# A change to a kernel

A Trainium2 kernel in raw Bass. Each change is traced through the code before it is run; then its result is given, and at the end why.

## The inputs

From the reference program:

~~~python
D_MODEL = 1024
BATCH = 1
SEQ = 512
DEPTH = 1
MLSTM_HEADS = 4
MLSTM_HEAD_DIM = D_MODEL // 8
MLSTM_WIDTH = MLSTM_HEADS * MLSTM_HEAD_DIM
HGRN_HEADS = 4
HGRN_HEAD_DIM = D_MODEL // 8
HGRN_WIDTH = HGRN_HEADS * HGRN_HEAD_DIM
MIX_WIDTH = MLSTM_WIDTH + HGRN_WIDTH
CONV_WIDTH = 4
MLSTM_CHUNK = 64
HGRN_CHUNK = 16
D_FF = ((8 * D_MODEL // 3 + 255) // 256) * 256
FFN_RESIDUAL_WEIGHT = 0.5
EPS = 1e-6
N_MOD = 9
M_NEG = -1e30
PROJ_SPLITS = [MLSTM_WIDTH, MLSTM_WIDTH, MLSTM_WIDTH, MLSTM_WIDTH, 2 * MLSTM_HEADS,
               HGRN_WIDTH, HGRN_WIDTH, HGRN_WIDTH, HGRN_WIDTH]
PROJ_WIDTH = sum(PROJ_SPLITS)
PROJ_IDX = list(np.cumsum(PROJ_SPLITS)[:-1])
DEPTH_2 = 2
N_MIXERS = 2
D_FF_2 = 4 * D_MODEL
NORM_EPS = 1e-6
GLA_HEADS = 4
GLA_DK = D_MODEL // 2 // GLA_HEADS
GLA_DV = D_MODEL // GLA_HEADS
GLA_GATE_RANK = 16
GLA_TAU = 16.0
GLA_CHUNK = 64
GLA_IN = 2 * GLA_HEADS * GLA_DK + 2 * D_MODEL + GLA_GATE_RANK
DIFF_HEADS = 8
DIFF_DV = 2 * DIFF_DH
Q_BLOCK = 128
def setup_inputs(seed=0):
    out = dict(first_inputs(seed))
    for name, value in second_inputs(seed + 1).items():
        if name != "x":
            out[name + "_2"] = value
    return out
def setup_inputs(seed=0):
    import zlib
    import numpy as np
    out = dict(_drawn_inputs(seed))
    spreads = {}
    factors = {'ffn1_pre_g': 4.922,
     'ffn1_post_g': 6.568,
     'mix_pre_g': 2.886,
     'mix_post_g': 3.35,
     'mlstm_conv_b': 64.0,
     'mlstm_norm_g': 20.392,
     'hgrn_lb_logits': 2.69,
     'hgrn_norm_g': 4.793,
     'ffn2_pre_g': 5.425,
     'ffn2_post_g': 7.495,
     'gla_b_a_2': 4.99,
     'gla_b_r_2': 8.0,
     'gla_norm_g_2': 5.782,
     'diff_lambda_2': 2.817,
     'diff_subln_g_2': 6.263}
    for name, (base, spread) in spreads.items():
        noise = np.random.default_rng([zlib.crc32(name.encode()), seed]).standard_normal(out[name].shape)
        drawn = base * np.exp(spread * noise) if base else spread * noise
        out[name] = __import__('jax').numpy.asarray(drawn.astype(out[name].dtype))
    for name, factor in factors.items():
        out[name] = (out[name] * factor).astype(out[name].dtype)
    return out
~~~

## The kernel

This version passes the check below. Parts that the changes do not touch are left out, as marked.

~~~python
import math
from collections import deque
from contextlib import ExitStack
import numpy as np
import concourse.bass as bass
from concourse import mybir
S = 512
D = 1024
NT = D // 128
EPS = 1e-6
NRAW = 6
NW = 4
# ... lines 13 to 50 left out
    at, out = 0, {}
# ... lines 52 to 83 left out
        self.make, self.sem, self.count, self.at, self.emptied = make, {}, {}, {}, {}
# ... lines 85 to 87 left out
    def up(self, kind, *key, bank=None):
        if kind not in self.sem:
            self.sem[kind] = self.make("s_" + kind)
        n = self.count[kind] = self.count.get(kind, 0) + 1
        if self.rehearsal:
            assert (kind, key) not in self.at, (kind, key)
            self.at[kind, key] = n
            if bank is not None:
                self.emptied[bank] = (kind, key)
        assert self.at[kind, key] == n, (kind, key)
        return self.sem[kind], 1
    def on(self, kind, *key):
        if self.rehearsal:
            return None, 1
        return self.sem[kind], self.at[kind, key]
class Banks:
# ... lines 104 to 107 left out
        self.turn, self.before = deque(range(len(self.tiles))), {}
    def take(self, key, hold):
        b = self.turn.popleft()
        if not hold:
            self.turn.append(b)
        before, self.before[b], self.of[key] = self.before.get(b), key, b
        return self.tiles[b], before
    def let_go(self, key):
        self.turn.append(self.of[key])
    def at(self, *key):
        return self.tiles[self.of.get(key, 0)]
# ... lines 119 to 124 left out
    def wait_ge(self, sem, value):
        if sem is None:
            return
        if self.seen.get(sem.name, 0) < value:
            self.seen[sem.name] = value
            self.engine.wait_ge(sem, value)
# ... lines 131 to 147 left out
def plan(k, dram):
# ... lines 149 to 153 left out
    def add(name, tag, width=1024):
        add_units(name, tag, 0, dram[name].shape[0], width)
    for b, n in (("ffn1", 3), ("mix", 0), ("ffn2", 3)):
# ... lines 157 to 190 left out
    k.home, k.before, at = [], [], 0
# ... lines 192 to 209 left out
        self.k, self.e, self.w, self.sig, self.u, self.ahead = k, e, Once(e), k.sig, 0, deque()
# ... lines 211 to 214 left out
class Pe(Engine):
    def bank(self, *key, hold=False):
        tile, before = self.k.banks.take(key, hold)
        if before is not None and not self.sig.rehearsal:
            self.w.wait_ge(*self.sig.on(self.sig.emptied[before][0], *self.sig.emptied[before][1]))
        return tile
    def linear(self, tag, x, order=range(8), kts=None, hold=False):
        w, sig, e, k = self.w, self.sig, self.e, self.k
        xh, xl, lo, st = x
        u = self.count(tag)
        out = self.bank("u", u, hold=hold)
# ... lines 226 to 233 left out
        slot, at = k.home[u]
# ... lines 235 to 241 left out
    def quadrants(self, tag, st):
# ... lines 243 to 247 left out
        for kt in range(NT):
            q = kt % 4
            w.wait_ge(*self.sig.on("yfull", st, kt))
# ... lines 251 to 254 left out
        w, sig = self.w, self.sig
# ... lines 256 to 269 left out
        w, sig, e, k = self.w, self.sig, self.e, self.k
        xh, xl, lo, st = x
# ... lines 272 to 304 left out
        k, w, sig = self.k, self.w, self.sig
# ... lines 306 to 312 left out
    def half_spread(self, st, t, key=None):
# ... lines 314 to 321 left out
        w, sig, e, k = self.w, self.sig, self.e, self.k
        xh, xl, lo, st = x
# ... lines 324 to 349 left out
        w, sig, e, k = self.w, self.sig, self.e, self.k
        xh, xl, lo, st = x
# ... lines 352 to 368 left out
        w, sig, e, k = self.w, self.sig, self.e, self.k
        xh, xl, lo, st = x
# ... lines 371 to 404 left out
    def shift_rows(self, p):
        w, sig, k = self.w, self.sig, self.k
        out = k.banks.at("shift", p % 2) if p > 1 else self.bank("shift", p % 2, hold=True)
# ... lines 408 to 411 left out
            q = kt % 4
            mm = self.e.matmul(out[32 * q:32 * q + 32, 0:256], k.sil[:, kt:kt + 1].to_broadcast([128, 32]),
                               k.first_shift[p][:, 256 * kt:256 * kt + 256], start=kt < 4, stop=kt >= 4)
        mm.then_inc(*sig.up("rows", "shift", p))
    def shift_turned(self, p):
        k = self.k
        out = k.banks.at("shift", p % 2)
        self.w.wait_ge(*self.sig.on("rowcp", "shift", p))
        for t in range(2):
            mm = self.e.matmul(out[:, 256 + 128 * t:384 + 128 * t], k.first_shift[p][:, 128 * t:128 * t + 128],
                               k.cst[:, QUAD_C:QUAD_C + 1].to_broadcast([128, 128]), start=True, stop=True)
        mm.then_inc(*self.sig.up("spread", "shift", p))
    def warm_early(self, n):
        out, before = self.k.banks.next()
        if before is not None and not self.sig.rehearsal:
            self.w.wait_ge(*self.sig.on(self.sig.emptied[before][0], *self.sig.emptied[before][1]))
        for _ in range(n):
            self.e.matmul(out[:, 0:256], self.k.ones, self.k.cst[:, 0:256], start=True, stop=True)
    def warm_cold(self, n):
        out, _ = self.k.banks.next()
        self.w.wait_ge(*self.sig.on("bias1", "ones"))
        for _ in range(n):
            self.e.matmul(out[:, 0:256], self.k.tm(7)[:, 0:128], self.k.tm(7)[:, 0:256], start=True, stop=True)
    def warm(self, n, wide=S):
        out, before = self.k.banks.next()
        self.w.wait_ge(self.k.s_cst, 16)
        if before is not None and not self.sig.rehearsal:
            self.w.wait_ge(*self.sig.on(self.sig.emptied[before][0], *self.sig.emptied[before][1]))
        for _ in range(n):
            self.e.matmul(out[:, 0:wide], self.k.ones, self.k.cst[:, 0:wide], start=True, stop=True)
    def column(self, out, col, sq, first, last, js=range(4)):
        for j in js:
            for p in (0, 32, 64, 96):
                mm = self.e.matmul(out[p:p + 32, col + j:col + j + 1], sq[:, 128 * j + p:128 * j + p + 32], self.k.one,
                                   start=first and j == js[0], stop=last and j == js[-1])
        return mm
    def wide_column(self, out, sq, first, last):
        for j in range(4):
            for p in (0, 32, 64, 96):
                mm = self.e.matmul(out[p:p + 32, 128 * j:128 * j + 32], sq[:, 128 * j + p:128 * j + p + 32],
                                   self.k.ones[:, 0:32], start=first and j == 0, stop=last and j == 3)
        return mm
    def rows(self, key, tiles):
        k = self.k
        out = self.bank("rows", *key)
        for q, t in enumerate(tiles):
            mm = self.e.matmul(out[32 * q:32 * q + 32, :], k.ones[:, 0:32], k.tm(t)[:, 0:S], start=True, stop=True)
        mm.then_inc(*self.sig.up("rows", *key))
    def turned_rows(self, key, tile, sel, bank, hold=False):
        n = sel.shape[-1]
        self.w.wait_ge(*self.sig.on("rowcp", *key))
        out = self.bank(*bank, hold=hold)
        for j in range(4):
            for p in (0, 32, 64, 96):
                mm = self.e.matmul(out[p:p + 32, n * j:n * j + n], tile[:, 128 * j + p:128 * j + p + 32], sel,
                                   start=True, stop=True)
        mm.then_inc(*self.sig.up("hcol", *key))
    def first_totals(self):
        k, w, sig = self.k, self.w, self.sig
        out = self.bank("S", "start")
        for n in range(4):
            w.wait_ge(*sig.on("sq", "start", n))
            self.wide_column(out, k.tm(n), n == 0, False)
        w.wait_ge(*sig.on("dsum", "start", 4))
        self.wide_column(out, k.tm(4), False, False)
        w.wait_ge(*sig.on("dsum", "start", 6))
        self.wide_column(out, k.tm(6), False, True).then_inc(*sig.up("tot", "start"))
    def bridge(self, st):
        w, sig, k = self.w, self.sig, self.k
        out, hz, cz = self.bank("S", st), self.bank("hz", st), self.bank("cz", st)
        w.wait_ge(*sig.on("sqadd", st, 6))
        self.wide_column(out, k.tm(4), True, False)
        w.wait_ge(*sig.on("dsum", st, 6))
        self.wide_column(hz, k.tm(0), True, False)
        w.wait_ge(*sig.on("czadd", st, 6))
        self.wide_column(cz, k.tm(6), True, False)
        w.wait_ge(*sig.on("sq", st, 7))
        self.wide_column(out, k.tm(5), False, True).then_inc(*sig.up("tot", st))
        w.wait_ge(*sig.on("hz", st, 7))
        self.wide_column(hz, k.tm(1), False, True).then_inc(*sig.up("tot", "hz", st))
# ... lines 492 to 502 stand in the diff
        for j in range(4):
            mm = e.transpose(out[:, 128 * j:128 * j + 128],
                             cols[:, col + step * j:col + step * j + 1].to_broadcast([128, 128]), k.ident)
        mm.then_inc(*self.sig.up("spread", *key))
    def root(self, st, warm=2):
        if warm:
            self.warm(warm)
        self.w.wait_ge(*self.sig.on("rrow", st))
        self.spread(("R", st), self.k.rs, 0)
        if warm:
            self.warm(warm)
    def ffn(self, st, counts, gated):
        k = self.k
        y = (k.yhi, k.ylo, "ylo", (st,))
        def up(g):
            tag, n = f"{st}_up{g}", counts[g] * (2 if gated else 1)
            done = 0
            if g == 0:
                done = 4 if gated else 3
                if not gated:
                    self.first_units([tag] * 3, y, "yhi", {"mlp0": "gla", "mlp1": "diff"}[st])
                elif st == "ffn1":
                    self.first_four(tag, y, "yhi")
                    for i in range(2):
                        k.banks.let_go(("shift", i))
                else:
                    self.four([tag] * 4, y, "yhi", 3, 2)
            for _ in range(done, n):
                self.linear(tag, y)
        def down(g):
            a = (k.ahi[st][g % 2], k.alo[st][g % 2], "alo", (st, g))
            last = not gated and g == len(counts) - 1
            for n in range(NT - HALVED[st] if last else NT):
                self.linear(f"{st}_dn{g}", a, kts=counts[g])
            if last:
                self.last_units(st, f"{st}_dn{g}", lambda kt: (a[0][:, kt, :], a[1][:, kt, :]), ("alo", st, g), HALVED[st])
        up(0)
        for g in range(1, len(counts)):
            up(g)
            down(g - 1)
        down(len(counts) - 1)
        if gated:
            self.bridge(st)
    def first_four(self, tag, x, hi):
        w, sig, e, k = self.w, self.sig, self.e, self.k
        xh, xl, lo, st = x
        us = [self.count(tag) for _ in range(4)]
        outs = [self.bank("u", u) for u in us]
        def high(kt, i):
            w.wait_ge(*sig.on(hi, *st, kt))
            w.wait_ge(*sig.on("whi", us[i]))
            c = slice(128 * kt, 128 * kt + 128)
            e.matmul(outs[i], k.whi[:, k.home[us[i]][0], c], xh[:, kt, :], start=kt == 0, stop=False)
            w.wait_ge(*sig.on("wlo", us[i]))
            e.matmul(outs[i], k.wlo[:, k.home[us[i]][0], c], xh[:, kt, :], start=False, stop=False)
        def low(kt, i):
            w.wait_ge(*sig.on(lo, *st, kt))
            mm = e.matmul(outs[i], k.whi[:, k.home[us[i]][0], 128 * kt:128 * kt + 128], xl[:, kt, :], start=False,
                          stop=kt == NT - 1)
            if kt == NT - 1:
                mm.then_inc(*sig.up("lin", us[i]))
        for n, step in enumerate(FIRST_STEPS):
            if n == 1:
                self.shift_rows(1)
                self.shift_turned(1)
            if n == 2:
                self.warm_early(3)
            for m, (i, a, b) in enumerate(step):
                if (n, m) == (3, 0):
                    self.shift_rows(2)
                if (n, m) == (3, 2):
                    self.shift_turned(2)
                if (n, m) == (4, 2):
                    self.shift_rows(3)
                if (n, m) == (5, 2):
                    self.shift_turned(3)
                for kt in range(a, b):
                    high(kt, i)
                    for at in range(max(kt - 1, 0), kt if kt < NT - 1 else NT):
                        low(at, i)
    def decay(self, st, q, kk, bg):
        w, sig, e, k = self.w, self.sig, self.e, self.k
# ... lines 585 to 632 left out
        w, sig, e, k = self.w, self.sig, self.e, self.k
# ... lines 634 to 636 left out
        at = 0
# ... lines 638 to 645 left out
    def mix(self):
        w, sig, e, k = self.w, self.sig, self.e, self.k
        y = (k.yhi, k.ylo, "ylo", ("mix",))
        self.four(["hq"] * 4, y, "yhi", 3, 2)
# ... lines 650 to 686 left out
        den = self.bank("rows", "den", hold=True)
# ... lines 688 to 722 left out
        self.turned_rows(("h",), k.tm(0)[:, 0:S], heads, ("hrow",), hold=True)
# ... lines 724 to 726 left out
        k.banks.let_go(("hrow",))
# ... lines 728 to 740 left out
        k.banks.let_go(("rows", "den"))
# ... lines 742 to 751 left out
        x = (k.yhi, k.ylo, "ylo", ("mixx",))
        order = [4, 5, 6, 7, 0, 1, 2, 3]
        self.pair(["wout", "wout"], x, "yhi", order, lambda kt: mlstm_spreads() if kt == 0 else None)
# ... lines 755 to 757 left out
    def gla(self):
        w, sig, e, k = self.w, self.sig, self.e, self.k
        y = (k.yhi, k.ylo, "ylo", ("gla",))
        self.four(["gq"] * 4, y, "yhi", 3, 2)
        self.quadrants("ga", "gla")
        first_key = self.linear("gk", y, hold=True)
# ... lines 764 to 772 left out
        k.banks.let_go(("u", first_key))
# ... lines 774 to 807 left out
        x = (k.yhi, k.ylo, "ylo", ("glax",))
        self.pair(["go", "go"], x, "yhi", hook=second)
        for _ in range(6 - HALVED["gla"]):
            self.linear("go", x)
        self.last_units("gla", "go", lambda kt: (k.yhi[:, kt, :], k.ylo[:, kt, :]), ("ylo", "glax"), HALVED["gla"])
    def diff(self):
        w, sig, e, k = self.w, self.sig, self.e, self.k
        y = (k.yhi, k.ylo, "ylo", ("diff",))
        self.first_units(["dqkv"] * 3, y, "yhi", "mlp0")
# ... lines 817 to 819 left out
        def part(n, kt):
# ... lines 821 to 823 left out
            if kt == 0:
                outs[u] = self.bank("u", u, hold=True)
            w.wait_ge(*sig.on("wlo", u))
            w.wait_ge(*sig.on("ylo", st, at))
            self.three(outs[u], u, kt, xh, xl, kt == 0, kt == last)
            if kt == last:
                k.banks.let_go(("u", u))
# ... lines 831 to 861 left out
        def values(s, h, i):
            out = self.bank("do", h, hold=True) if i == 0 else k.banks.at("do", h)
# ... lines 864 to 869 left out
            if i == 3:
                k.banks.let_go(("do", h))
        def norm_columns(h):
            g, n, end = k.dgroups[h]
            if n == 0:
                self.bank("drow", g, hold=True)
            w.wait_ge(*sig.on("hsq", "d", h))
            self.column(k.banks.at("drow", g), 4 * n, k.tm(2 + h % 2), True, True).then_inc(*sig.up("hcol", "d", h))
            if end and g != 2:
                k.banks.let_go(("drow", g))
# ... lines 880 to 883 left out
        for s in range(34):
# ... lines 885 to 904 left out
            if s == 32:
                k.banks.let_go(("drow", 2))
# ... lines 907 to 917 left out
        self.last_units("diff", "do", lambda kt: k.x_in("diffx", kt), ("ylo", "diffx"), HALVED["diff"])
    def program(self):
# ... lines 920 to 930 left out
        self.ffn("ffn2", FFN_GROUPS, True)
# ... lines 932 to 938 left out
class Act(Engine):
# ... lines 940 to 988 left out
    def last_units(self, st, g, tag, nx=None, v_shift=None):
        k, w, sig, e = self.k, self.w, self.sig, self.e
        first = NT - HALVED[st]
        us = [self.count(tag) for _ in range(first, NT)]
        self.prep_to(us[-1])
        def squared(n, t):
            w.wait_ge(*sig.on("acc", st, g, n, t))
            w.wait_ge(*sig.on("sqadd", st, n - 3, *((t,) if n - 3 >= first else ())))
            self.square("sq", (st, n, t), half_of(k.tm(5 + (n - 1) % 3)[:, 0:S], t), half_of(k.h[:, n, :], t))
        def root(t):
            c = slice(2 * t, 2 * t + 2)
            w.wait_ge(*sig.on("tot", st, t))
            e.activation(k.rs[:, c], k.banks.at("S", st)[:, c], k.ACT.Sqrt, bias=k.eps, scale=1.0 / D).then_inc(
                *sig.up("rsq", st, t, bank=("S", st) if t else None))
        def high(n, t):
            w.wait_ge(*sig.on("scaled", nx, n, t))
            w.wait_ge(*sig.on("mod", v_shift))
            e.activation(half_of(k.yhi[:, n, :], t), half_of(k.tm(n)[:, 0:S], t), k.ACT.Identity,
                         bias=k.mod[:, 8 * v_shift + n:8 * v_shift + n + 1]).then_inc(
                *sig.up("yhi", nx, n, *(() if t else (0,))))
        self.ready_root()
        if nx:
            self.prep_to(us[-1] + 1)
        for n in range(first, NT):
            squared(n, 0)
        root(0)
        if nx is None:
            for n in range(END_POOL):
                w.wait_ge(*sig.on("acc", st, g, n))
                e.activation(half_of(k.tm(n)[:, 0:S], 1), half_of(k.h[:, n, :], 1), k.ACT.Copy,
                             scale=k.pc("final_g_2", n)).then_inc(*sig.up("gained", n))
            for n in range(first, NT):
                squared(n, 1)
            root(1)
            w.wait_ge(*sig.on("spread", "R", st, 2))
            w.wait_ge(*sig.on("crow", 2))
            e.activation(k.crow[:, 0:256], k.banks.at("R", st, 2)[:, 256:512], k.ACT.Copy).then_inc(
                *sig.up("gained", "R", bank=("R", st, 2)))
            for n in range(END_POOL):
                w.wait_ge(*sig.on("ended", n))
                e.dma_start(half_of(k.out[n], 1), half_of(k.tm(n)[:, 0:S], 1)).then_inc(k.s_tile[n], 16)
            return
        squared(5, 1)
        self.prep_to(us[-1] + 2)
        high(0, 0)
        high(1, 0)
        squared(6, 1)
        self.prep_to(us[-1] + 3)
        for n in range(2, 5):
            high(n, 0)
        squared(7, 1)
        for n in range(5, 7):
            high(n, 0)
        root(1)
        high(7, 0)
        self.prep_to(us[-1] + 4)
        for n in range(NT):
            high(n, 1)
    def bridge_square(self, st, n, z):
        k, w, sig = self.k, self.w, self.sig
        if n == 7:
            self.ready_root()
        if n >= 2:
            w.wait_ge(*sig.on("sqadd", st, n - 1))
            w.wait_ge(*sig.on("czadd", st, n - 1))
        self.square("sq", (st, n), k.tm(4 if n == 0 else 5)[:, 0:S], z)
        w.wait_ge(*sig.on("coef", st + "z"))
        self.e.activation(k.tm(6 if n == 0 else 7)[:, 0:S], z, k.ACT.Square, scale=k.coef[:, 8 + n:9 + n]).then_inc(
            *sig.up("cz", st, n))
    def root(self, st):
        k = self.k
        self.w.wait_ge(*self.sig.on("tot", st))
        self.w.wait_ge(k.s_near, 16)
        self.e.activation(k.rs[:, 0:4], k.banks.at("S", st)[:, 0:S:128], k.ACT.Sqrt, bias=k.eps,
                          scale=1.0 / D).then_inc(*self.sig.up("rsq", st, bank=("S", st) if st != "start" else None))
    def rows_out(self, key, t):
        self.w.wait_ge(*self.sig.on("rows", *key))
        self.e.activation(self.k.tm(t)[:, 0:S], self.k.banks.at("rows", *key), self.k.ACT.Copy).then_inc(
            *self.sig.up("rowcp", *key, bank=("rows", *key)))
    def columns_root(self, kind, key, out, n, bank):
        k = self.k
        self.e.activation(out[:, 0:n], k.banks.at(*bank)[:, 0:n], k.ACT.Sqrt, bias=k.eps,
# ... lines 1071 to 1079 stand in the diff
        w.wait_ge(*sig.on("ssum", sums[:-1]))
        self.e.activation(k.rs[:, 4:8], k.rs[:, 8:12], k.ACT.Sqrt, bias=k.eps,
                          scale=1.0 / D).then_inc(*sig.up("rsq", sums))
# ... lines 1083 to 1095 stand in the diff
            w.wait_ge(*sig.on("rows", "shift", p))
            self.e.activation(k.first_shift[p][:, 0:256], k.banks.at("shift", p % 2)[:, 0:256], k.ACT.Copy).then_inc(
                *sig.up("rowcp", "shift", p))
        self.root("start")
        rows_out(0)
        for n in range(NT):
            if n in (0, 1):
                self.prep_to(n)
            if n == 2:
                rows_out(1)
            if n == 4:
                rows_out(2)
                self.prep_to(3)
            if n == 6:
                rows_out(3)
            w.wait_ge(*sig.on("scaled", "ffn1", n))
            w.wait_ge(*sig.on("mod0", n // 2))
            self.e.activation(k.yhi[:, n, :], k.tm(n)[:, 0:S], k.ACT.Identity,
                              bias=k.mod[:, n:n + 1]).then_inc(*sig.up("yhi", "ffn1", n))
            if n == 2:
                self.prep_to(2)
    def ffn(self, st, counts, gated):
        k, w, sig, e = self.k, self.w, self.sig, self.e
        fn = k.ACT.Silu if gated else k.ACT.Relu
        before = []
        def up(g):
            for i in range(counts[g]):
                tag, first = f"{st}_up{g}", (g, i) == (0, 0)
                if first:
                    self.four([tag] * 4)
                u = self.unit(tag)
                buf = k.tm(len(before) % 4)[:, 0:S]
                w.wait_ge(*sig.on("lin", u))
                if len(before) >= 4:
                    w.wait_ge(*sig.on("alo", *before[-4]))
                before.append((st, g, i))
                e.activation(buf, k.banks.at("u", u), fn).then_inc(*sig.up("hid", st, g, i, bank=("u", u)))
                if gated:
                    self.unit(tag)
                w.wait_ge(*sig.on("hid2", st, g, i))
                if g >= 2 and i == 0:
                    w.wait_ge(*sig.on("lin", k.last[f"{st}_dn{g - 2}"]))
                e.activation(k.ahi[st][g % 2][:, i, :], buf, k.ACT.Copy).then_inc(*sig.up("ahi", st, g, i))
        def down(g):
            for n in range(NT - HALVED[st] if not gated and g == 3 else NT):
                u = self.unit(f"{st}_dn{g}")
                if gated and g == 0:
                    w.wait_ge(*sig.on("lin", u))
                    e.activation(k.yac[st][:, n, :], k.banks.at("u", u), k.ACT.Copy).then_inc(
                        *sig.up("yac", st, n, bank=("u", u)))
                if g == len(counts) - 1:
                    if n == NT - 1:
                        self.prep_to(self.u + NW - 2)
                    w.wait_ge(*sig.on("acc", st, g, n))
                    if gated:
                        self.bridge_square(st, n, k.yac[st][:, n, :])
                    else:
                        self.square_end(st, n)
        up(0)
        for g in range(1, len(counts)):
            up(g)
            down(g - 1)
        down(len(counts) - 1)
    def to_y(self, st, n, src, *ready):
        self.w.wait_ge(*self.sig.on(*ready))
        hi, _ = self.k.x_in(st, n)
        self.e.activation(hi, d4(src) if len(hi.shape) == 3 else src, self.k.ACT.Copy).then_inc(
            *self.sig.up("yhi", st, n))
    def decay(self, st, bg):
        k, w, sig, e = self.k, self.w, self.sig, self.e
        bg()
        for n, hh in enumerate(k.levels[st]):
            for h in range(4):
                if hh < 16:
                    continue
                if hh == 16:
                    w.wait_ge(*sig.on("attd", st, h, n))
                    for p in (0, 32, 64, 96):
                        act = e.activation(k.attd[st][p:p + 32, h, :, p:p + 32], d4(k.near[:, h, :])[p:p + 32], k.ACT.Copy)
                    act.then_inc(*sig.up("atto", st, h, n))
# ... lines 1176 to 1195 left out
    def mix(self):
        k, w, sig, e, F = self.k, self.w, self.sig, self.e, self.k.ACT
# ... lines 1198 to 1213 left out
        for i in range(4):
# ... lines 1215 to 1217 left out
            if i == 0:
                w.wait_ge(*sig.on("gsel", "sum"))
                w.wait_ge(k.s_par, 16)
                e.activation(gts[0:8, 0:S], k.banks.at("mif")[0:8, :], F.Identity,
# ... lines 1222 to 1237 left out
        bank = k.banks.at("gsel")
# ... lines 1239 to 1339 left out
    def gla(self):
        k, w, sig, e, F = self.k, self.w, self.sig, self.e, self.k.ACT
# ... lines 1342 to 1353 left out
        for i in range(4):
            w.wait_ge(*sig.on("gz", i))
            e.activation(z[i], k.banks.at("gz", i), F.Identity, bias=k.pc("gla_b_a_2", i)).then_inc(
# ... lines 1357 to 1414 left out
        k, w, sig, e, F = self.k, self.w, self.sig, self.e, self.k.ACT
# ... lines 1416 to 1509 left out
    def program(self):
        k, w, sig, e = self.k, self.w, self.sig, self.e
# ... lines 1512 to 1523 left out
        self.prenorm("ffn2", "mixh", 6)
        self.ffn("ffn2", FFN_GROUPS, True)
# ... lines 1526 to 1534 left out
class Dve(Engine):
# ... lines 1536 to 1538 left out
    def prep_to(self, u):
        k, w, sig, e, ALU = self.k, self.w, self.sig, self.e, self.k.ALU
        place = k.place["lin", min(u, len(k.lin) - 1)]
        while self.pos <= place:
# ... lines 1543 to 1546 left out
            if kind == "lin":
# ... lines 1548 to 1554 left out
                e.tensor_tensor(k.wlo[:, home, at:at + width], raw[:, 0:width], k.f(k.whi[:, home, at:at + width]),
                                ALU.subtract).then_inc(*sig.up("wlo", what))
            else:
                self.ada(*what)
    def ada(self, v, n):
        k, w, sig = self.k, self.w, self.sig
        at = 8 * v + n
# ... lines 1562 to 1569 left out
        self.e.scalar_tensor_tensor(raw, raw, 1.0, k.crow[:, :], k.ALU.mult, k.ALU.mult,
                                    accum_out=k.mod[:, at:at + 1]).then_inc(*sig.up("ada", v, n))
    def need(self, v):
# ... lines 1573 to 1579 left out
        self.e.tensor_tensor(k.mod[:, 8 * v:8 * v + 8], k.mod[:, 8 * v:8 * v + 8], bias,
                             k.ALU.add).then_inc(*self.sig.up("mod", v))
# ... lines 1582 to 1605 left out
    def last_units(self, st, g, tag, v_gate, nx=None, pre=None, v_shift=None, v_scale=None):
        k, w, sig, e, ALU = self.k, self.w, self.sig, self.e, self.k.ALU
        A = k.coef[:, 0:8]
# ... lines 1609 to 1619 left out
        def scaled(n, t):
            w.wait_ge(*sig.on("spread", "R", st, t))
            if nx:
                w.wait_ge(*sig.on("coef", nx))
            e.scalar_tensor_tensor(half_of(k.tm(n)[:, 0:S], t), half_of(k.h[:, n, :], t),
                                   A[:, n:n + 1] if nx else k.pc("final_g_2", n), half_of(k.banks.at("R", st, t), t), ALU.mult,
                                   ALU.mult).then_inc(
                *sig.up("scaled" if nx else "final", *((nx,) if nx else ()), n, t,
                        bank=("R", st, t) if n == 7 else None))
        def low(n, t):
            key = (nx, n) if t else (nx, n, 0)
            w.wait_ge(*sig.on("yhi", *key))
            e.scalar_tensor_tensor(half_of(k.ylo[:, n, :], t), half_of(k.tm(n)[:, 0:S], t),
                                   k.mod[:, 8 * v_shift + n:8 * v_shift + n + 1], half_of(k.f(k.yhi[:, n, :]), t),
                                   ALU.add, ALU.subtract).then_inc(*sig.up("ylo", *key))
        for n in range(first, NT - 1):
            added(n, 0)
        if nx is None:
# ... lines 1638 to 1640 left out
            for n in range(6):
                scaled(n, 0)
            added(7, 1)
            for n in range(6, NT):
                scaled(n, 0)
            root(1)
            for n in range(END_POOL, NT):
                scaled(n, 1)
            return
        self.need(v_scale)
        w.wait_ge(*sig.on("mod", v_scale))
        e.scalar_tensor_tensor(A, k.mod[:, 8 * v_scale:8 * v_scale + 8], 1.0, pre, ALU.add,
                               ALU.mult).then_inc(*sig.up("coef", nx))
        self.need(v_shift)
# ... lines 1655 to 1658 left out
        scaled(0, 0)
        scaled(1, 0)
# ... lines 1661 to 1663 left out
        for n in range(2, 5):
            scaled(n, 0)
            low(n - 1, 0)
        added(7, 1)
        for n in range(5, 7):
            scaled(n, 0)
            low(n - 1, 0)
        root(1)
        scaled(7, 0)
# ... lines 1673 to 1675 left out
        scaled(0, 1)
        for n in range(1, NT):
            scaled(n, 1)
# ... lines 1679 to 1681 left out
    def first_norm(self, g):
        k, w, sig, e, ALU = self.k, self.w, self.sig, self.e, self.k.ALU
        A, one = k.coef[:, 0:8], k.coef[:, 8:16]
# ... lines 1685 to 1699 left out
        e.tensor_copy(k.rs[:, 8:12], k.banks.at("S", "start")[:, 0:S:128]).then_inc(
            *sig.up("ssum", "start", bank=("S", "start")))
        R = k.banks.at("R", "start")
        def low(n):
            w.wait_ge(*sig.on("yhi", "ffn1", n))
            e.scalar_tensor_tensor(k.ylo[:, n, :], k.tm(n)[:, 0:S], k.mod[:, n:n + 1], k.f(k.yhi[:, n, :]), ALU.add,
                                   ALU.subtract).then_inc(*sig.up("ylo", "ffn1", n))
        def shift(p):
            w.wait_ge(*sig.on("spread", "shift", p))
            e.tensor_tensor(k.mod[:, 2 * p:2 * p + 2], k.banks.at("shift", p % 2)[:, 256:S:128], k.pc("ada_b", 2 * p, 2),
                            ALU.add).then_inc(*sig.up("mod0", p, bank=("shift", p % 2) if p > 1 else None))
        for n in range(NT):
            w.wait_ge(*sig.on("bias1"))
            w.wait_ge(*sig.on("ada", 1, n))
            e.scalar_tensor_tensor(A[:, n:n + 1], k.mod[:, 8 + n:9 + n], one[:, n:n + 1], g[:, n:n + 1], ALU.add,
                                   ALU.mult).then_inc(*sig.up("coef", "ffn1", n))
            w.wait_ge(*sig.on("spread", "R", "start"))
            w.wait_ge(*sig.on("coef", "ffn1", n))
            e.scalar_tensor_tensor(k.tm(n)[:, 0:S], k.h[:, n, :], A[:, n:n + 1], R, ALU.mult, ALU.mult).then_inc(
                *sig.up("scaled", "ffn1", n, bank=("R", "start") if n == 7 else None))
            if n == 0:
                shift(0)
                self.prep_to(0)
                self.ada(1, 1)
                low(0)
            elif n == 1:
                self.prep_to(1)
                low(1)
                shift(1)
                self.ada(1, 2)
            else:
                if n + 1 < NT:
                    self.ada(1, n + 1)
                low(n)
                if n in (3, 5):
                    shift((n + 1) // 2)
                if n in (2, 4):
                    self.prep_to(2 if n == 2 else 3)
    def coefficients(self, st, g, v_gate, half):
        k = self.k
        self.need(v_gate)
        self.w.wait_ge(*self.sig.on("mod", v_gate))
        self.e.scalar_tensor_tensor(k.coef[:, 8:16], k.mod[:, 8 * v_gate:8 * v_gate + 8], half, g, k.ALU.mult,
                                    k.ALU.mult).then_inc(*self.sig.up("coef", st + "z"))
    def add(self, st, n, buf):
        k, w, sig = self.k, self.w, self.sig
        if n > 1:
            w.wait_ge(*sig.on("dsum", st, n - 1))
        self.e.tensor_tensor(k.tm(0)[:, 0:S], k.tm(0)[:, 0:S], buf, k.ALU.add).then_inc(*sig.up("dsum", st, n))
    def bridge_product(self, st, n, z):
        k, w, sig, e = self.k, self.w, self.sig, self.e
        if n >= 2:
            w.wait_ge(*sig.on("dsum", st, n - 1))
        w.wait_ge(*sig.on("coef", st + "z"))
        self.e.scalar_tensor_tensor(k.tm(0 if n == 0 else 1)[:, 0:S], z, k.coef[:, 8 + n:9 + n], k.h[:, n, :],
                                    k.ALU.mult, k.ALU.mult).then_inc(*sig.up("hz", st, n))
        if 0 < n < NT - 1:
            w.wait_ge(*sig.on("hz", st, n))
            self.add(st, n, k.tm(1)[:, 0:S])
    def bridge(self, st, nx, z, g, v_shift, v_scale):
        k, w, sig, e, ALU = self.k, self.w, self.sig, self.e, self.k.ALU
        A, C = k.coef[:, 0:8], k.coef[:, 8:16]
        r, r2, total, t = k.rs[:, 0:4], k.rs[:, 4:8], k.rs[:, 8:12], k.rs[:, 12:16]
        hz, cz = k.banks.at("hz", st)[:, 0:S:128], k.banks.at("cz", st)[:, 0:S:128]
        self.need(v_scale)
        w.wait_ge(*sig.on("mod", v_scale))
        e.scalar_tensor_tensor(A, k.mod[:, 8 * v_scale:8 * v_scale + 8], 1.0, g, ALU.add,
                               ALU.mult).then_inc(*sig.up("coef", nx))
        self.need(v_shift)
        self.root(st)
        w.wait_ge(*sig.on("rrow", st))
        e.tensor_tensor(r2, r, r, ALU.mult).then_inc(*sig.up("ssum", "step", st, 0))
        w.wait_ge(*sig.on("tot", "hz", st))
        e.tensor_tensor(t, hz, r, ALU.mult).then_inc(*sig.up("ssum", "step", st, 1, bank=("hz", st)))
        w.wait_ge(*sig.on("ssum", "step", st, 1))
        e.scalar_tensor_tensor(total, t, 2.0, total, ALU.mult, ALU.add).then_inc(*sig.up("ssum", "step", st, 2))
        w.wait_ge(*sig.on("tot", "cz", st))
        w.wait_ge(*sig.on("ssum", "step", st, 2))
        e.tensor_tensor(t, cz, r2, ALU.mult).then_inc(*sig.up("ssum", "step", st, 3, bank=("cz", st)))
        w.wait_ge(*sig.on("ssum", "step", st, 3))
        e.tensor_tensor(total, total, t, ALU.add).then_inc(*sig.up("ssum", "step", st, 4))
        w.wait_ge(*sig.on("ssum", "step", st, 4))
        e.tensor_scalar(total, total, 0.0, None, ALU.max).then_inc(*sig.up("ssum", st))
        R, R2 = k.banks.at("R", st), k.banks.at("R", st + "h")
# ... lines 1784 to 1799 stand in the diff
        w.wait_ge(*sig.on("post", st, 0))
        e.tensor_tensor(k.h[:, 0, :], k.h[:, 0, :], k.tm(0)[:, 0:S], ALU.add).then_inc(*sig.up("hv", st, 0))
        post(1)
        scaled(0)
        post(2)
        for n in range(1, NT):
            scaled(n)
            if n == 1:
                low(0)
                post(3)
                continue
            low(n - 1)
            if n == 2:
                self.prep_to(self.u + NW - 1)
            if n + 2 < NT:
                post(n + 2)
        low(7)
    def gated(self, st, g, n, u, v_gate, t=None):
        k, w = self.k, self.w
        self.need(v_gate)
        w.wait_ge(*self.sig.on("mod", v_gate))
        w.wait_ge(*self.sig.on("half" if t == 0 else "lin", u))
        h, y = k.h[:, n, :], k.banks.at("half" if t == 0 else "u", u)
        if t is not None:
            h, y = half_of(h, t), half_of(y, t)
        self.e.scalar_tensor_tensor(h, y, k.mod[:, 8 * v_gate + n:8 * v_gate + n + 1], h, k.ALU.mult, k.ALU.add).then_inc(
            *self.sig.up("acc", st, g, n, *(() if t is None else (t,)), bank=("half" if t == 0 else "u", u)))
    def ffn(self, st, counts, gated, v_gate, post_g=None):
        k, w, sig, e, ALU = self.k, self.w, self.sig, self.e, self.k.ALU
        at = 0
        def up(g):
            nonlocal at
            for i in range(counts[g]):
                tag, first = f"{st}_up{g}", (g, i) == (0, 0)
                if first:
                    self.four([tag] * 4)
                buf = k.tm(at % 4)[:, 0:S]
                at += 1
                u = self.unit(tag)
                if gated:
                    u = self.unit(tag)
                    w.wait_ge(*sig.on("lin", u))
                w.wait_ge(*sig.on("hid", st, g, i))
                e.tensor_tensor(buf, buf, k.banks.at("u", u) if gated else buf, ALU.mult).then_inc(
                    *sig.up("hid2", st, g, i, bank=("u", u) if gated else None))
                w.wait_ge(*sig.on("ahi", st, g, i))
                e.tensor_tensor(k.alo[st][g % 2][:, i, :], buf, k.f(k.ahi[st][g % 2][:, i, :]),
                                ALU.subtract).then_inc(*sig.up("alo", st, g, i))
        def down(g):
            for n in range(NT - HALVED[st] if not gated and g == 3 else NT):
                u = self.unit(f"{st}_dn{g}")
                if not gated:
                    if g:
                        w.wait_ge(*sig.on("acc", st, g - 1, n))
                    self.gated(st, g, n, u, v_gate)
                elif g:
                    if g == 1:
                        w.wait_ge(*sig.on("yac", st, n))
                    else:
                        w.wait_ge(*sig.on("acc", st, g - 1, n))
                    w.wait_ge(*sig.on("lin", u))
                    yac = k.yac[st][:, n, :]
                    if g == 2 and n == NT - 1:
                        self.prep_to(self.u + NW - 2)
                    e.tensor_tensor(yac, yac, k.banks.at("u", u), ALU.add).then_inc(
                        *sig.up("acc", st, g, n, bank=("u", u)))
                    if g == 2:
                        w.wait_ge(*sig.on("acc", st, g, n))
                        self.bridge_product(st, n, yac)
        up(0)
        for g in range(1, len(counts)):
            up(g)
            down(g - 1)
        if gated:
            self.coefficients(st, post_g, v_gate, 0.5)
        down(len(counts) - 1)
    def to_y(self, st, n, src):
        self.w.wait_ge(*self.sig.on("yhi", st, n))
        hi, lo = self.k.x_in(st, n)
        self.e.tensor_tensor(lo, d4(src) if len(hi.shape) == 3 else src, self.k.f(hi),
                             self.k.ALU.subtract).then_inc(*self.sig.up("ylo", st, n))
    def decay(self, st, q, kk, fd, forget, bg):
        k, w, sig, e, ALU = self.k, self.w, self.sig, self.e, self.k.ALU
# ... lines 1883 to 1919 left out
    def mix(self):
        k, w, sig, e, ALU = self.k, self.w, self.sig, self.e, self.k.ALU
# ... lines 1922 to 1925 left out
        e.tensor_tensor(lbc[:, 1, :], l0, lbc[:, 0, :], ALU.subtract).then_inc(*sig.up("lbd", 1))
        e.tensor_tensor(lbc[:, 2, :], l1, lbc[:, 0, :], ALU.subtract).then_inc(*sig.up("lbd", 2))
# ... lines 1928 to 1966 left out
        e.scalar_tensor_tensor(lf, k.banks.at("gsel")[0:4, :], 0.0, w1, ALU.min, ALU.subtract).then_inc(
# ... lines 1968 to 1973 left out
        e.tensor_tensor(gts, gts, bsum, ALU.subtract).then_inc(*sig.up("gate", 3))
# ... lines 1975 to 2079 left out
    def gla(self):
        k, w, sig, e, ALU = self.k, self.w, self.sig, self.e, self.k.ALU
# ... lines 2082 to 2092 left out
        for i in range(4):
            w.wait_ge(*sig.on("gl", i, 2))
            e.scalar_tensor_tensor(z[i], z[i], 0.0, l[i], ALU.min, ALU.subtract).then_inc(*sig.up("gls", i, 0))
# ... lines 2096 to 2150 left out
    def diff(self):
        k, w, sig, e, ALU = self.k, self.w, self.sig, self.e, self.k.ALU
# ... lines 2153 to 2161 left out
        e.tensor_scalar(kf, kf, MAGIC, None, ALU.subtract).then_inc(*sig.up("dang", 3))
# ... lines 2163 to 2192 left out
        e.tensor_tensor(k.lamb[:, 4:5], k.lamb[:, 3:4], k.lamb[:, 2:3], ALU.subtract).then_inc(
            *sig.up("dang", "lam", 4))
        w.wait_ge(*sig.on("dang", "lam", 4))
        e.tensor_scalar(k.lamb[:, 4:5], k.lamb[:, 4:5], LAMBDA_INIT, None, ALU.subtract).then_inc(
# ... lines 2197 to 2199 left out
        def variance(g):
            first = sum(k.dsizes[:g])
            last, n = first + k.dsizes[g] - 1, 4 * k.dsizes[g]
            sums = k.dsum[:, 4 * first:4 * first + n]
            w.wait_ge(*sig.on("dcm", 4 * last + 3, 1))
            e.scalar_tensor_tensor(sums, sums, EPS, sums, ALU.mult, ALU.mult).then_inc(*sig.up("deps", g))
            w.wait_ge(*sig.on("deps", g))
            w.wait_ge(*sig.on("hcol", "d", last))
            e.scalar_tensor_tensor(k.hs[g][:, 0:n], k.banks.at("drow", g)[:, 0:n], 1 / 128, sums, ALU.mult,
# ... lines 2209 to 2267 left out
    def program(self):
        k, w, sig, e, pc = self.k, self.w, self.sig, self.e, self.k.pc
# ... lines 2270 to 2273 left out
        self.bridge("mix", "ffn2", k.mix_out, pc("ffn2_pre_g", 0, 8), 6, 7)
        self.ffn("ffn2", FFN_GROUPS, True, 8, pc("ffn2_post_g", 0, 8))
        self.bridge("ffn2", "gla", lambda n: k.yac["ffn2"][:, n, :], pc("norm_g_2", 0, 8), 9, 10)
# ... lines 2277 to 2284 left out
class Pool(Engine):
    def squares(self, st):
        k, w, sig, ALU = self.k, self.w, self.sig, self.k.ALU
# ... lines 2288 to 2303 left out
        k, w, sig, ALU = self.k, self.w, self.sig, self.k.ALU
# ... lines 2305 to 2309 left out
                self.e.tensor_tensor(acc, acc, k.tm(total + 1)[:, 0:S], ALU.add).then_inc(*sig.up(kind + "add", st, n))
# ... lines 2311 to 2314 left out
        k, w, sig = self.k, self.w, self.sig
# ... lines 2316 to 2335 left out
    def program(self):
        k, w, sig, e, ALU = self.k, self.w, self.sig, self.e, self.k.ALU
        self.bridge("ffn1")
        w.wait_ge(*sig.on("ylo", "mix", 0))
# ... lines 2340 to 2353 left out
        self.bridge("ffn2")
        w.wait_ge(*sig.on("ylo", "gla", 0))
# ... lines 2356 to 2378 left out
class Sp(Engine):
    def program(self):
        k, w, sig, e = self.k, self.w, self.sig, self.e
# ... lines 2382 to 2395 left out
        for n, (kind, what) in enumerate(k.stream):
# ... lines 2397 to 2414 left out
            if what == k.first["dqkv"] + NW - 1:
                w.wait_ge(*sig.on("ylo", "diff", 0))
# ... lines 2417 to 2423 left out
def build_program(nc, dram, out):
# ... lines 2425 to 2430 left out
    with ExitStack() as ctx:
# ... lines 2432 to 2436 left out
        k.yhi = sb("yhi", [128, NT, S], f32r)
        k.ylo = sb("ylo", [128, NT, S], f32r)
# ... lines 2439 to 2444 left out
        k.mod = sb("mod", [128, 168])
# ... lines 2446 to 2452 left out
        k.tm = lambda i: tmps[:, i, :]
# ... lines 2454 to 2456 left out
        k.banks = Banks([ctx.enter_context(nc.psum_tensor(f"bank{i}", [128, S], fp32))[:, :] for i in range(8)])
# ... lines 2458 to 2485 left out
        hidden("ffn2", FFN_GROUPS)
# ... lines 2487 to 2518 left out
        k.sig = Signals(sem)
# ... lines 2520 to 2527 left out
        k.x_in = lambda st, kt: six[kt] if st == "diffx" and kt < 6 else (k.yhi[:, kt, :], k.ylo[:, kt, :])
# ... lines 2529 to 2576 left out
def lay_out(x):
# ... lines 2578 to 2600 left out
    for b in ("ffn1", "ffn2"):
        gate, up, down = (x[f"{b}_w_{p}"][0] for p in ("gate", "up", "down"))
# ... lines 2603 to 2648 left out
~~~

## The check

Each version is built for the chip and then run in the instruction-level simulator with its race detector on. The run must end, and the outputs must be finite and agree with the reference within bounds. A version can fail by a data race, a semaphore race, a deadlock, NaN or inf, wrong values, a read of memory that it has not written, or a refusal by the build. The simulator fills memory that was never written with NaN and refuses most reads of bytes that still belong to an earlier tile.

## Change 1, to the kernel above

~~~diff
--- before.py
+++ after.py
@@ -492,11 +492,15 @@
         w.wait_ge(*sig.on("cz", st, 7))
         self.wide_column(cz, k.tm(7), False, True).then_inc(*sig.up("tot", "cz", st))
         self.warm(1, 256)
+        for i in range(2):
+            self.bank("sy", st, i, hold=True)
         self.root(st, 0)
         self.warm(1, 256)
         self.w.wait_ge(*sig.on("rrow", st + "h"))
         self.spread(("R", st + "h"), k.rs, 4)
         self.warm(2)
+        for i in range(2):
+            k.banks.let_go(("sy", st, i))
     def spread(self, key, cols, col, step=1):
         e, k = self.e, self.k
         out = self.bank(*key)
@@ -1071,9 +1075,10 @@
                           scale=k.row_scale[key[0]]).then_inc(*self.sig.up(kind, *key, bank=bank))
     def prenorm(self, st, sums, v_shift):
         k, w, sig = self.k, self.w, self.sig
+        def scaled(n):
+            return k.banks.at("sy", sums[:-1], n % 2)
         def whole(n):
-            w.wait_ge(*sig.on("ylo", st, n))
-            self.e.activation(k.tm(n)[:, 0:S], k.tm(n)[:, 0:S], k.ACT.Identity,
+            self.e.activation(k.tm(n)[:, 0:S], scaled(n), k.ACT.Identity,
                               bias=k.mod[:, 8 * v_shift + n:8 * v_shift + n + 1]).then_inc(*sig.up("yfull", st, n))
         self.root(sums[:-1])
         self.prep_to(self.u + NW - 1)
@@ -1083,13 +1088,10 @@
         for n in range(NT):
             w.wait_ge(*sig.on("scaled", st, n))
             w.wait_ge(*sig.on("mod", v_shift))
-            self.e.activation(k.yhi[:, n, :], k.tm(n)[:, 0:S], k.ACT.Identity,
+            self.e.activation(k.yhi[:, n, :], scaled(n), k.ACT.Identity,
                               bias=k.mod[:, 8 * v_shift + n:8 * v_shift + n + 1]).then_inc(*sig.up("yhi", st, n))
-            if st != "ffn2" and n > 1:
-                whole(n - 2)
-        if st != "ffn2":
-            whole(6)
-            whole(7)
+            if st != "ffn2":
+                whole(n)
     def first_norm(self):
         k, w, sig = self.k, self.w, self.sig
         def rows_out(p):
@@ -1784,16 +1786,23 @@
         def post(n):
             e.scalar_tensor_tensor(k.tm(n)[:, 0:S], z(n), C[:, n:n + 1], R, ALU.mult, ALU.mult).then_inc(
                 *sig.up("post", st, n, bank=("R", st) if n == 7 else None))
+        def y(n):
+            return k.banks.at("sy", st, n % 2)
         def scaled(n):
             w.wait_ge(*sig.on("hp" if n else "hv", st, n))
             w.wait_ge(*sig.on("coef", nx))
             w.wait_ge(*sig.on("spread", "R", st + "h"))
-            e.scalar_tensor_tensor(k.tm(n)[:, 0:S], k.h[:, n, :], A[:, n:n + 1], R2, ALU.mult, ALU.mult).then_inc(
+            if n >= 2:
+                w.wait_ge(*sig.on("ylo", nx, n - 2))
+            e.scalar_tensor_tensor(y(n), k.h[:, n, :], A[:, n:n + 1], R2, ALU.mult, ALU.mult).then_inc(
                 *sig.up("scaled", nx, n, bank=("R", st + "h") if n == 7 else None))
         def low(n):
             w.wait_ge(*sig.on("yhi", nx, n))
-            e.scalar_tensor_tensor(k.ylo[:, n, :], k.tm(n)[:, 0:S], k.mod[:, 8 * v_shift + n:8 * v_shift + n + 1],
-                                   k.f(k.yhi[:, n, :]), ALU.add, ALU.subtract).then_inc(*sig.up("ylo", nx, n))
+            if nx != "ffn2":
+                w.wait_ge(*sig.on("yfull", nx, n))
+            e.scalar_tensor_tensor(k.ylo[:, n, :], y(n), k.mod[:, 8 * v_shift + n:8 * v_shift + n + 1],
+                                   k.f(k.yhi[:, n, :]), ALU.add, ALU.subtract).then_inc(
+                *sig.up("ylo", nx, n, bank=("sy", st, n % 2) if n >= 6 else None))
         w.wait_ge(*sig.on("spread", "R", st))
         post(0)
         self.root(st + "h")
~~~

### Trace

1. The diff, hunk by hunk.
 - `Pe.bridge`: after the `cz` totals and a `warm(1, 256)`, two PSUM banks are taken with `hold=True` under `("sy", st, 0)` and `("sy", st, 1)`. They are let go after the last `warm(2)`.
 - `Act.prenorm`: `scaled(n)` names bank `("sy", sums[:-1], n % 2)`. `whole(n)` reads it, writes `tm(n)`, and loses its `ylo` wait.
 - `Act.prenorm` loop: `yhi` reads the bank. `whole(n)` follows at once for `st != "ffn2"`, and the tail `whole(6)`, `whole(7)` goes.
 - `Dve.bridge`: `scaled(n)` writes `y(n)` instead of `tm(n)` and waits on `ylo n-2`. `low(n)` reads `y(n)`, waits on `yfull` unless `nx` is `ffn2`, and names `("sy", st, n % 2)` emptied for n = 6 and 7.

2. Do the names agree? `take` stores the tuple `("sy", st, i)`, and `at("sy", st, n % 2)` looks up the same tuple. ACT uses `sums[:-1]`; for `prenorm("ffn2", "mixh", 6)` that is `"mix"`, the `st` of DVE's `self.bridge("mix", "ffn2", ...)`. The existing `self.root(sums[:-1])` depends on the same slice, since it looks up `("S", st)`. The names agree.

3. Bank rotation by hand. Let `turn` be [0..7] when the bridge starts. S=0, hz=1, cz=2 leave [3,4,5,6,7,0,1,2]. sy0=3 and sy1=4 are popped and not appended: [5,6,7,0,1,2]. R=5, Rh=6, giving [7,0,1,2,5,6]; after the `let_go` calls it is [7,0,1,2,5,6,3,4]. No bank is lost. Are enough free? In ffn1 the shift banks are let go in `up(0)`; in mix `("hrow",)` and `("rows", "den")` are let go. Six rotating banks serve the two spreads and the warms. The body of `next()` is left out; its result is used as a scratch bank with its `before`.

4. May DVE write bank 3 while the former user is still there? `Pe.bank` waits on `emptied[before]` for banks 3 and 4, after a down unit in the gated case. That wait stands before `self.spread(("R", st + "h"), k.rs, 4)` on PE, and DVE's `scaled` has `w.wait_ge(*sig.on("spread", "R", st + "h"))`. The former reader is therefore ordered before the new writer. `warm(1, 256)` just before the take may write bank 3 with matmuls that raise nothing. The Trainium skill's TensorE page states that MATMULs complete in program order, so the increment on the later transpose covers them. Warms after the take cannot select banks 3 or 4 if `next` looks at `turn`, since neither bank is in it. This closes on the spread wait.

5. Operand legality. `scaled`: output fp32 PSUM, inputs `k.h` (SBUF) and R2 (PSUM), scalar `A[:, n:n+1]` in SBUF. That is one PSUM tensor input. `low`: inputs `y(n)` (PSUM) and `yhi` (SBUF), output SBUF. The PSUM page allows VectorE one PSUM tensor input and 4-byte writes; banks are `[128, S]` fp32, 2 KiB, a full bank. ScalarE may read PSUM. All legal.

6. First trips. DVE: `scaled(0)` writes bank 3. ACT waits `scaled 0`, reads bank 3 for `yhi 0`, then `whole(0)` reads bank 3 and writes `tm(0)`, raising `yfull 0`. DVE: `post(2)`, `scaled(1)` into bank 4, `low(0)` after `yhi 0` and `yfull 0`, `post(3)`. Trip n=2: `scaled(2)` waits `ylo 0`, already issued, then writes bank 3. Both ACT reads of value 0 preceded `low(0)`, so they are ordered before this write. Does ACT touch bank 3 while DVE does? `low(0)` starts only after both ACT reads finish; for `ffn2` only `yhi` reads and is waited for. The bank collision rule holds.

7. Middle and last. n=5: `scaled(5)` waits `ylo 3`, issued as `low(3)` in trip 4; then `low(4)`, `post(7)`. n=7: `scaled(7)` waits `ylo 5`, issued in trip 6; `low(6)`, and last `low(7)`. Could there be a cycle? `low(n)` needs `yhi n` and `yfull n`, and ACT needs only `scaled n` and `mod` for them. The old `whole(n)` waited on `ylo n`, which would have closed a cycle with the new wait in `low`; that line is removed. No cycle.

8. `tm(n)` is now overwritten by ACT's `whole(n)`. Who still reads the `post` value in it? The addition into h raises `hv 0` or `hp n`; `scaled(n)` waits for it, and ACT waits for `scaled n`. The order is transitive. DVE's `low` no longer reads `tm(n)`, so the removed `ylo` wait protected nothing that remains. `quadrants` still waits `yfull`.

9. The removed tail also told ACT that `ylo 7` had happened. Does later ACT work need that? Its next unit evacuations wait on `lin`, and a unit's matmuls consume every `xl[:, kt, :]`, hence `ylo 7`. In ffn2 `tm(0)` is first written after `lin`. No printed line leans on the lost wait.

10. Release of the banks. The next taker of bank 3 has before `("sy", st, 0)`, whose `emptied` entry is `("ylo", (nx, 6))`; bank 4 has `("ylo", (nx, 7))`. These are the last reads of each bank, and each follows ACT's reads. Both entries exist, so the lookup does not fail.

11. Does the new rotation block PE? The next four units take 7,0,1,2: the former down unit, S, hz, cz, all emptied. The take after that selects bank 5 and waits `post 7`. Does `post(7)` need PE's new work? It comes on DVE after `scaled(5)` and `low(4)`, which need Pool's additions and ACT's `yhi`/`yfull`, none of which needs the new units. The preparations reach `self.u + NW - 1`, four units with NW = 4 slots; their slots are those of finished units. This costs time, not a deadlock. The body of `four` is left out.

12. Semaphores: `ylo` is raised by DVE alone, `yhi` and `yfull` by ACT alone, in fixed program order with values from the rehearsal. The new DVE waits meet unique counts. The arithmetic has the same operands in fp32, only stored in PSUM, so values do not move.

13. Weighing: no fault was found. The riskiest access is DVE's `scaled(n)` writing the bank that ACT and DVE's own `low(n - 2)` read for n-2; DVE's own read is closed by `w.wait_ge(*sig.on("ylo", nx, n - 2))`, and ACT's reads by the `yhi` wait and, unless `nx` is `ffn2`, the `yfull` wait in `low`. What remains open is only the left-out `next` and `four`. The forecast is a pass.

Verdict before the run: it passes the check (chance of passing: 87 in 100).

### Result

The version passed the check. It also gave the right result on a Trainium2 chip.

## Why change 1 passed

A near version failed with a data race:

~~~text
RaceCondition: Single-core race (core 0)
WRITE(bank6) without proper synchronization with prior op READ(bank6) which is DVE instruction #271, but this WRITE is only synchronized with DVE instructions through #269.
Prior Instruction I-16033 : DVE TensorScalarPtr wait:S[s_yfull]>=1 out=[dt.float32r@ylo_set:[[4096, 128], [1, 512]]] in=[dt.float32@bank6_set:[[512, 128], [1, 512]], dt.float32@mod_set+24:[[168, 128], [1, 1]], dt.float32@yhi_set:[[4096, 128], [1, 512]]] op0=AluOpType.add reverse0=False op1=AluOpType.subtract reverse1=False apply_transpose=False is_tensor_scalar_addr=False is_scalar_tensor_tensor=True is_tensor_tensor_scan=False negate_second_output=False  update:S[s_ylo]++1
[cut]
~~~

From that version to this one:

~~~diff
--- before.py
+++ after.py
@@ -1793,4 +1793,6 @@
             w.wait_ge(*sig.on("coef", nx))
             w.wait_ge(*sig.on("spread", "R", st + "h"))
+            if n >= 2:
+                w.wait_ge(*sig.on("ylo", nx, n - 2))
             e.scalar_tensor_tensor(y(n), k.h[:, n, :], A[:, n:n + 1], R2, ALU.mult, ALU.mult).then_inc(
                 *sig.up("scaled", nx, n, bank=("R", st + "h") if n == 7 else None))
~~~

The weakest place is the two-bank ring. DVE's `scaled(n)` overwrites the bank that ACT's `yhi` and `whole` and DVE's own `low(n - 2)` read. In this version `w.wait_ge(*sig.on("ylo", nx, n - 2))` orders that write after `low(n - 2)`. `low` itself waits on `yhi` and, unless `nx` is `ffn2`, on `yfull`, so the ACT reads are covered too.

The near version lacks exactly that wait. Its message names the prior read: a DVE instruction that waits `S[s_yfull]>=1`, reads `bank6_set` and `mod_set+24`, and writes `ylo_set`. This matches `low(0)` of the first bridge. The unnamed WRITE is likely `scaled(2)`, the next writer of that bank.

The printed order is `post(2)`, `scaled(1)`, `low(0)`, `post(3)`, `scaled(2)`. With `low(0)` as #271, `post(2)` would be #269, which `scaled(2)` likely reaches through its `hp` wait. Program order on DVE did not satisfy the checker. The deciding rule, that a DVE write must be synchronized with an earlier DVE read of the same bytes, comes from the message.

The Trainium skill's VectorE page measures stale same-engine reads after writes, not this write after a read. Harm on a chip from the near version is unclear and not run.

The trace in hindsight. The forecast was right. Steps 6 and 7 decided it: they walk the ring and find each rewrite behind `ylo n-2`, and step 13 names that wait as the closing line. The near version's message confirms that choice. Step 3's bank numbers rest on an assumed start of the rotation; the message shows bank6 in the near version. Steps 3 and 4 rest partly on the left-out body of `next`, and step 11 on `four` and the weight slots. The pass settles those doubts for the simulator, and the right result on the chip supports the version there.

To carry over. When separate buffers are replaced by a ring of two PSUM banks, check that each rewrite waits on the last reader of the previous value, even when that reader is an earlier instruction on the same VectorE queue.
